# A change to a kernel

A Trainium2 kernel in raw Bass. Each change is traced through the code before it is run; then its result is given, and at the end why.

## The inputs

From the reference program:

~~~python
D_MODEL = 2048
BATCH = 1
SEQ = 256
DEPTH = 1
N_MEM = 256
MLA_HEADS = 16
QK_NOPE_DIM = 128
QK_ROPE_DIM = 64
V_HEAD_DIM = 128
KV_LORA_RANK = 512
QK_HEAD_DIM = QK_NOPE_DIM + QK_ROPE_DIM
SOFTMAX_SCALE = QK_HEAD_DIM ** -0.5
ROPE_THETA = 10000.0
Q_BLOCK = 128
LRU_WIDTH = D_MODEL
LRU_BLOCKS = 16
LRU_BLOCK_DIM = LRU_WIDTH // LRU_BLOCKS
LRU_CONV_WIDTH = 4
LRU_C = 8.0
X_HEADS = 4
X_HEAD_DIM = 128
D_FF = 5632
FFN_CONV_WIDTH = 3
EPS = 1e-6
Q_COLS = MLA_HEADS * QK_HEAD_DIM
IN_SIZES = (Q_COLS, KV_LORA_RANK, QK_ROPE_DIM, LRU_WIDTH, LRU_WIDTH, D_MODEL, D_MODEL)
IN_COLS = sum(IN_SIZES)
IN_SPLIT_IDX = tuple(int(v) for v in np.cumsum(IN_SIZES)[:-1])
kernel_name = "hybrid_mla_rglru_gated_merge_layer"
~~~

The reference program's inputs, by name, type and shape:

~~~text
x: float32 [1, 256, 2048]
mem: float32 [1, 256, 2048]
positions: int32 [1, 256]
g_pre_mix: float32 [1, 2048]
g_post_mix: float32 [1, 2048]
w_in: float32 [1, 2048, 11840]
g_ckv: float32 [1, 512]
w_ukv: float32 [1, 512, 4096]
w_o_mla: float32 [1, 2048, 2048]
w_conv_lru: float32 [1, 4, 2048]
b_conv_lru: float32 [1, 2048]
w_rg: float32 [1, 16, 128, 128]
b_rg: float32 [1, 16, 128]
w_ig: float32 [1, 16, 128, 128]
b_ig: float32 [1, 16, 128]
lru_lambda: float32 [1, 2048]
w_o_lru: float32 [1, 2048, 2048]
w_out: float32 [1, 2048, 2048]
g_pre_x: float32 [1, 2048]
g_post_x: float32 [1, 2048]
g_mem: float32 [1, 2048]
w_cq: float32 [1, 2048, 512]
w_ck: float32 [1, 2048, 512]
w_cv: float32 [1, 2048, 512]
w_co: float32 [1, 512, 2048]
g_pre_ffn: float32 [1, 2048]
g_post_ffn: float32 [1, 2048]
w_up: float32 [1, 2048, 11264]
w_fconv: float32 [1, 3, 11264]
b_fconv: float32 [1, 11264]
w_down: float32 [1, 5632, 2048]
~~~

## The kernel

This version passes the check below. Parts that the changes do not touch are left out, as marked.

~~~python
from contextlib import ExitStack
import concourse.bass as bass
from concourse import mybir
F32 = mybir.dt.float32
F32R = mybir.dt.float32r
I32 = mybir.dt.int32
ALU = mybir.AluOpType
ACT = mybir.ActivationFunctionType
AX = mybir.AxisListType.X
P = 128
D = 2048
T = 256
KT = D // P
HEADS, NOPE, ROPE = 16, 128, 64
QH = NOPE + ROPE
RANK = 512
# ... lines 17 to 20 left out
GROUPS = [(0, 16), (16, 16), (32, 12)]
EPS = 1e-6
SLOTS = 4
LEAD = 2
# ... lines 25 to 28 left out
OFF_GL = OFF_GM + D
# ... lines 30 to 39 left out
SCALE = QH ** -0.5
TERMS = [(0, 0), (1, 0), (0, 1)]
XSCALE = 128 ** -0.5
# ... lines 43 to 68 stand in the diff
    def __init__(self, after, trips, ends, crosses=True, twice=()):
        self.trips, self.ends, self.n = trips, ends, len(ends)
        self.p0 = after.p_end if after else 0
        self.t0 = after.t_end if after else 0
        self.g0 = after.g_end if after else 0
        self.x0 = after.x_end if after else 0
        self.used, self.done, g = [], [], 0
# ... lines 76 to 79 left out
        self.steps, self.tiles = g, sum(ends)
        self.p_end = self.p0 + self.n * trips
        self.t_end = self.t0 + self.tiles * trips
        self.g_end = self.g0 + self.steps * trips
        self.x_end = self.x0 + (self.tiles * trips if crosses else 0)
        self.twice = (after.twice if after else []) + [self.p0 + c for c in twice]
# ... lines 86 to 92 left out
    def g(self, i, off):
        return i * self.steps + self.g0 + off
    def landed(self, i, c):
        at = self.p0 + c
# ... lines 97 to 120 left out
for _half in range(2):
    PH_GL.append(Phase(PH_OL[-1] if PH_OL else PH_LRU, 1, [0] * 12, twice=GL_FIRST[_half]))
    PH_OL.append(Phase(PH_GL[-1], 1, [0] * 8))
PH_WO = Phase(PH_OL[-1], 4, [0] * 4)
PH_CK = Phase(PH_WO, 1, [0, 2, 0, 2])
PH_CQ = Phase(PH_CK, 1, [0, 2, 0, 2])
PH_CV = Phase(PH_CQ, 1, [0, 2, 0, 2])
PH_CO = Phase(PH_CV, 1, [0] * 4)
# ... lines 129 to 138 stand in the diff
    def w3(ap):
        return ap.rearrange("(k p) c -> p k c", p=P)
    w_in, w_ukv, w_om, w_ol, w_out = (w3(a[n][0]) for n in ("w_in", "w_ukv", "w_o_mla", "w_o_lru", "w_out"))
    w_ck, w_cv, w_cq, w_co = (w3(a[n][0]) for n in ("w_ck", "w_cv", "w_cq", "w_co"))
    w_up, w_dn = w3(a["w_up"][0]), w3(a["w_down"][0])
# ... lines 144 to 149 left out
    with ExitStack() as ctx:
# ... lines 151 to 155 left out
        wsp = sb("wsp", [P, SLOTS, 2, 2048], F32R)
        hsp = sb("hsp", [P, KT, 2 * T], F32R)
# ... lines 158 to 162 left out
        cols_in = sb("cols_in", [P, KT + KT * T])
# ... lines 164 to 171 left out
        st = sb("st", [P, 96])
        eps = sb("eps", [P, 1])
        nst = sb("nst", [P, 4, 20])
        ps = ctx.enter_context(nc.psum_tensor("ps", [P, 8, 512], F32))
# ... lines 176 to 178 left out
        a_tok = big_a[:, :, :].rearrange("p (m k) t -> p m (k t)", m=2)
        b_tok = big_b[:, :, :].rearrange("p (m k) t -> p m (k t)", m=2)
        out_sb = raw[:, 0:2, :]
        x3_tok, y_tok = a_tok, b_tok
        h_forms = nc.alloc_sbuf_tensor_at("h_forms", [P, 4, 4, 2, P], F32R, offset=cols_in_at + 4 * KT)
        sums = nc.dram_tensor("sums", (len(SUMS), P, 1024), F32, kind="Internal").ap()
        x3_kept = nc.dram_tensor("x3_kept", (P, 2, D), F32, kind="Internal").ap()
        g_row, sq_junk = raw[:, 2, :], raw[:, 3, :]
        LAST = [slice(D - 512 + h * T, D - 512 + (h + 1) * T) for h in range(2)]
# ... lines 188 to 215 left out
        UR, UC = [s(0), s(1), s(4), s(5)], [s(2), s(3), s(6), s(7)]
# ... lines 217 to 221 left out
        hi_done, lo_done, gemm_step = sem("hi_done"), sem("lo_done"), sem("gemm_step")
        cross_done, tile_out = sem("cross_done"), sem("tile_out")
# ... lines 224 to 260 left out
        up_ready, up_bias, up_conv, gelu_done, hid_out, hid_hi, hid_lo = (
            sem(n) for n in ("up_ready", "up_bias", "up_conv", "gelu_done", "hid_out", "hid_hi", "hid_lo"))
        dn_done, y_out, g_in = sem("dn_done"), sem("y_out"), sem("g_in")
        x3_spilled, x3_back = sem("x3_spilled"), sem("x3_back")
        y_kept, fm_raw, fm_hi, fm_lo, sums_step, sums_made, q1_out, dn_out = (
            sem(n) for n in ("y_kept", "fm_raw", "fm_hi", "fm_lo", "sums_step", "sums_made", "q1_out", "dn_out"))
        h_form_raw, h_form_hi, h_form_lo, gl_q1, gl_done, gl_out, gl_gate, ol_done, ol_out = (
            sem(n) for n in ("h_form_raw", "h_form_hi", "h_form_lo", "gl_q1", "gl_done", "gl_out", "gl_gate", "ol_done", "ol_out"))
        fin_sq, fin_out, y_half, y_part, y_gain, fin_scale, fin_diag, fin_mm, fin_first = (
            sem(n) for n in ("fin_sq", "fin_out", "y_half", "y_part", "y_gain", "fin_scale", "fin_diag", "fin_mm", "fin_first"))
# ... lines 271 to 282 left out
        def quarter(b):
            return slice(b * 512, (b + 1) * 512)
        half = RANK + ROPE
        def dn_plain_bank(h, m, b):
            return 4 * h + 2 * m + b
        def free_step(ph, c):
            return ph.g(0, ph.used[c - SLOTS]) if c >= SLOTS else ph.g0
        def load_cols(eng, n):
            k, count = X_GROUPS[n]
            cols = slice(KT + k * T if n else 0, KT + (k + count) * T)
            eng.dma_start(cols_in[:, cols], a["x_cols"][:, cols]).then_inc(x_in[n], 16)
        def load_rows(eng, m):
            eng.dma_start(a_tok[:, m, :], x_tok[:, m, :]).then_inc(x_rows_in[m], 16)
        def load_half(eng, c, k):
            eng.dma_start(raw[:, c, k * half:(k + 1) * half], w_in[:, 2 * c + k, OFF_CKV:OFF_LX]).then_inc(
                landed[c] if k else first_in[c], 16)
        def xst(h, n):
            at = 64 + 8 * h + 2 * n
            return st[:, at:at + 2]
        def col(base, m):
            return par[:, bass.ds(m + base, 1)]
        def piece_size(ph, i, c):
            if ph is PH_A:
# ... lines 306 to 311 stand in the diff
            return 2048
        block = ctx.enter_context(nc.Block())
        def rounds(eng, ph, body, first_apart=False, last_apart=False):
            first, n = int(first_apart), ph.trips - last_apart
            if first_apart:
                body(0)
            if n - first == 1:
                body(first)
            else:
                with eng.Fori(first, n) as i:
                    body(i)
            if last_apart:
                body(ph.trips - 1)
        @block.sync
        def _(sp):
            def piece(ph, i, c, k, cols, src):
                if not isinstance(i, int) or ph.p(i, c) >= SLOTS:
                    sp.wait_ge(lo_done, ph.p(i, c) - SLOTS + 1)
                slot = (ph.p0 + c) % SLOTS
                dst = raw[:, slot, 0:k * cols].rearrange("p (k c) -> p k c", k=k)
                sp.dma_start(dst, src).then_inc(landed[slot], 16)
# ... lines 333 to 335 left out
            def plain(ph, w, base=0):
# ... lines 337 to 388 left out
            def first_blocks(ph, c, w, k, c0):
                slot = (ph.p0 + c) % SLOTS
                sp.wait_ge(lo_done, ph.p(0, c) - SLOTS + 1)
                sp.dma_start(raw[:, slot, 512:1024], w[:, k, c0 + 512:c0 + 1024]).then_inc(landed[slot], 16)
                sp.dma_start(raw[:, slot, 1024:2048], w[:, k + 1, c0:c0 + 1024]).then_inc(landed[slot], 16)
            def made_sums(ph, c, at):
                slot = (ph.p0 + c) % SLOTS
                sp.wait_ge(lo_done, ph.p(0, c) - SLOTS + 1)
                sp.wait_ge(sums_step, sums_ready(at))
                sp.dma_start(raw[:, slot, 0:1024], sums[at]).then_inc(landed[slot], 16)
            for h in range(2):
                for c, (kind, pair) in enumerate(GL_PLAN[h]):
                    c0, k = OFF_GL + 1024 * h, 2 * pair
# ... lines 402 to 409 left out
            for p in range(16):
                k, c0 = 2 * (p % 8), (p // 8) * 1024
                piece(PH_WO, p // 4, p % 4, 2, 1024, w_out[:, k:k + 2, c0:c0 + 1024])
            plain(PH_CK, w_ck)
            plain(PH_CQ, w_cq)
            plain(PH_CV, w_cv)
            for c in range(4):
                piece(PH_CO, 0, c, 1, D, w_co[:, c:c + 1, :])
            for n, ((f0, fn), up, dn) in enumerate(zip(GROUPS, PH_UP, PH_DN)):
                def up_cols(i):
# ... lines 420 to 440 stand in the diff
                sp.wait_ge(fin_out, count)
                sp.dma_start(out_tok[:, m, cols], out_sb[:, m, cols]).then_inc(out_stored, 16)
            for b in range(4):
                store(0, quarter(b), b + 1)
            for b in range(1, 4):
                store(1, quarter(b), 4 + b)
            sp.wait_ge(out_stored, 16 * 9)
        @block.tensor
        def _(pe):
            last_in = {}
            def enter(ph, banks):
                need = max([last_in[b] + 1 for n, b in enumerate(banks)
                            if b in last_in and last_in[b] > ph.t0 + n - len(banks)] or [0])
                if need:
                    pe.wait_ge(tile_out, need)
                for n, b in enumerate(banks):
                    last_in[b] = ph.t_end - len(banks) + n
            def claim(ph, i, j, back=4):
                if not isinstance(i, int) or ph.t(i, j) >= back:
                    pe.wait_ge(tile_out, ph.t(i, j) + 1 - back)
            def arrive(ph, i, c):
                pe.wait_ge(lo_done, ph.p(i, c) + 1)
# ... lines 463 to 518 left out
            def rows_mm(bank, src, k, m, c, cols, first, last):
                for t, (part, low) in enumerate(TERMS):
                    mm = pe.matmul(ps[:, bank, :], src[:, k, low * T + m * P:low * T + (m + 1) * P], wsp[:, c, part, cols],
                                   start=(first and t == 0), stop=(last and t == 2))
                return mm
# ... lines 524 to 545 left out
            for c in range(8):
                slot = c % SLOTS
                wv = [wsp[:, slot, part, 0:2 * half].rearrange("p (k c) -> p k c", k=2) for part in range(2)]
                for k in range(2):
                    x = hsp[:, 2 * c + k, :]
                    first, last = (c, k) == (0, 0), (c, k) == (7, 1)
# ... lines 552 to 793 left out
            for p in range(16):
# ... lines 795 to 797 left out
                pair = (2 * (p % 8), 2 * (p % 8) + 1)
# ... lines 799 to 885 left out
            def turn_x3(m, ks):
                for k in ks:
# ... lines 888 to 893 left out
                    bank, n = X3_AT[k]
# ... lines 895 to 916 left out
            for n, ((f0, fn), up, dn) in enumerate(zip(GROUPS, PH_UP, PH_DN)):
# ... lines 918 to 920 left out
                def up_round(i, first=False):
                    def x3_ready(k):
                        if k == 2:
                            turn_x3(1, range(4, 8))
                        if k in (6, 10):
                            for m in range(2):
                                turn_x3(m, range(k + 2, k + 6))
                        pe.wait_ge(x3_lo, k + 1)
                    def rr_sum():
                        pe.wait_ge(diag_made, 2)
                        for m in range(2):
                            mm = pe.matmul(ps[:, 4, m * P:(m + 1) * P], ones[:, :], diag[m], start=True, stop=True)
                        mm.then_inc(rr_mm, 1)
                    if first:
                        high_first(up, 0)
                    for c in range(2):
                        wide_piece(up, i, c, asp, x3_ready if first else None, paced=first, skip=2 if first and c == 0 else 0)
                    wide_piece(up, i, 2, asp)
                    if first:
                        rr_sum()
                    wide_piece(up, i, 3, asp)
# ... lines 942 to 945 left out
                else:
                    rounds(pe, up, up_round)
                def dn_half(h):
                    q1, q6, q7, q5 = (4 * (1 - h) + b for b in range(4))
                    def x_mm(c, k, m, b, first=False, last=False):
                        at = (k % 2) * 1024 + b * 512
                        return rows_mm(dn_plain_bank(h, m, b), hsp, k, m, c % SLOTS, slice(at, at + 512), first, last)
                    def block(k, m):
# ... lines 954 to 968 stand in the diff
                        if c == firsts[0] and 2 * n + h:
                            pe.wait_ge(dn_out, 16 * n + 8 * h)
                        if c == mine[0]:
                            for m in range(2):
                                if h == 0:
                                    pe.wait_ge(tile_out, up.t_end - 2 + 2 * m)
# ... lines 975 to 977 left out
                        elif c == mine[-1]:
                            for m in range(2):
                                for b in range(2):
                                    for k in (k0, k1):
                                        mm = x_mm(c, k, m, b, last=(k == k1))
                                    if (m, b) != (1, 1):
                                        mm.then_inc(dn_done, 1)
# ... lines 985 to 989 left out
                        elif kind == "first":
                            form_mm(q1, block(k0, 0), slot, 1, c == firsts[0], c == firsts[-1])
                            form_mm(dn_plain_bank(h, 0, 1), block(k1, 0), slot, 3, False, False)
                            mm = form_mm(dn_plain_bank(h, 0, 0), form(pair, 3), slot, 2, False, False)
                        else:
                            first, last = c == mades[0], c == mades[-1]
                            form_mm(q5, form(pair, 1), slot, 0, first, last)
                            form_mm(q7, form(pair, 0), slot, 1, first, last)
# ... lines 998 to 1044 stand in the diff
                pe.matmul(ps[:, 1, 0:T], diag[0], yg[:, 1, 0:T], start=False, stop=True).then_inc(fin_mm, 1)
        @block.scalar
        def _(act):
            def root(n, out_, in_, scale=1.0):
                act.wait_ge(var_ready, n)
                act.activation(out_, in_, ACT.Sqrt, scale=scale).then_inc(root_ready, 1)
            def hi(ph, i, c):
                p0 = ph.p0 + c
                if isinstance(i, int) and ph.p(i, c) >= PIECES:
                    return
                if c >= SLOTS and c - SLOTS < ph.n:
                    act.wait_ge(gemm_step, ph.g(i, ph.used[c - SLOTS]))
                elif isinstance(i, int) and i and ph.n == SLOTS:
                    act.wait_ge(gemm_step, ph.g(i - 1, ph.used[c]))
                elif not isinstance(i, int) or ph.g(i, 0) > 0:
                    act.wait_ge(gemm_step, ph.g(i, 0))
                act.wait_ge(landed[p0 % SLOTS], ph.landed(i, c))
                n = piece_size(ph, i, c)
                act.activation(wsp[:, p0 % SLOTS, 0, 0:n], raw[:, p0 % SLOTS, 0:n], ACT.Copy).then_inc(hi_done, 1)
            def cross(ph, i, j, slot=None, bank=None, scaled=None, scale=1.0):
                slot = j % 4 if slot is None else slot
                bank = j % 4 if bank is None else bank
                act.wait_ge(gemm_step, ph.g(i, ph.done[j]))
                if not isinstance(i, int) or ph.t(i, j) >= 3:
                    act.wait_ge(tile_out, ph.t(i, j) - 2)
# ... lines 1070 to 1085 left out
            def half_high(c, k):
                act.wait_ge(landed[c] if k else first_in[c], 16)
                cols = slice(k * half, (k + 1) * half)
# ... lines 1089 to 1251 left out
            def made_high(ph, c, at):
                slot = (ph.p0 + c) % SLOTS
                act.wait_ge(gemm_step, free_step(ph, c))
                act.wait_ge(landed[slot], ph.landed(0, c))
                act.wait_ge(sums_made, at + 1)
                act.activation(wsp[:, slot, 0, :], raw[:, slot, :], ACT.Copy).then_inc(hi_done, 1)
            def first_high(ph, c):
                slot = (ph.p0 + c) % SLOTS
                act.wait_ge(gemm_step, free_step(ph, c))
                act.wait_ge(landed[slot], ph.landed(0, c))
                act.activation(wsp[:, slot, 0, 512:2048], raw[:, slot, 512:2048], ACT.Copy).then_inc(hi_done, 1)
# ... lines 1263 to 1440 left out
            for n, ((f0, fn), up, dn) in enumerate(zip(GROUPS, PH_UP, PH_DN)):
                def up_round(i, first=False, formed=None):
# ... lines 1443 to 1453 left out
                    def pair(v):
# ... lines 1455 to 1464 left out
                    for e in range(2):
                        act.wait_ge(up_conv, i * 4 + 2 * f0 + e + 1)
                        act.activation(UC[e], UC[e], ACT.Gelu_apprx_tanh).then_inc(gelu_done, 1)
                    if not first:
                        hi(up, i, 5)
                    pair(1)
                    bias(1)
                    for e in range(2):
# ... lines 1473 to 1530 stand in the diff
            act.wait_ge(y_half, 2)
            y_square(1, LAST[1], 48)
            act.wait_ge(fin_sq, 9)
            act.wait_ge(var_ready, 10)
            act.activation(st[:, 5:6], st[:, 48:49], ACT.Sqrt, scale=1.0 / D, bias=st[:, 51:52]).then_inc(root_ready, 1)
            act.wait_ge(fin_scale, 1)
            act.activation(diag[0], ident[:, :], ACT.Copy, scale=st[:, 27:28]).then_inc(fin_diag, 1)
# ... lines 1538 to 1544 left out
        def _(dve):
            own = Tally(dve, dve_self)
            def lo(ph, i, c):
                p0 = ph.p0 + c
                if isinstance(i, int) and ph.p(i, c) >= PIECES:
                    return
                dve.wait_ge(hi_done, ph.p(i, c) + 1)
                n, slot = piece_size(ph, i, c), p0 % SLOTS
                dve.tensor_tensor(wsp[:, slot, 1, 0:n], raw[:, slot, 0:n], wsp[:, slot, 0, 0:n].bitcast(F32),
                                  ALU.subtract).then_inc(lo_done, 1)
            def add(ph, i, j, dst, slot=None, bank=None):
                slot = j % 4 if slot is None else slot
                bank = j % 4 if bank is None else bank
# ... lines 1558 to 1588 left out
            def half_low(c, k):
                dve.wait_ge(hi_done if k else first_hi, c + 1)
                cols = slice(k * half, (k + 1) * half)
# ... lines 1592 to 1671 left out
            def q_out(ph, i):
                low, high = slice(0, 64), slice(64, P)
# ... lines 1674 to 1853 left out
            def sums_rest(ph, c):
                first, made = (raw[:, (ph.p0 + at) % SLOTS, :] for at in (c, c + 1))
                for at in (c, c + 1):
                    dve.wait_ge(landed[(ph.p0 + at) % SLOTS], ph.landed(0, at))
                own.link(dve.tensor_tensor(made[:, 1024:1536], made[:, 0:512], first[:, 1024:1536], ALU.add))
                dve.tensor_tensor(made[:, 1536:2048], made[:, 1024:1536], first[:, 1536:2048], ALU.add).then_inc(sums_made, 1)
            def first_low(ph, c):
                slot = (ph.p0 + c) % SLOTS
                dve.wait_ge(hi_done, ph.p(0, c) + 1)
                dve.tensor_tensor(wsp[:, slot, 1, 512:2048], raw[:, slot, 512:2048], wsp[:, slot, 0, 512:2048].bitcast(F32),
                                  ALU.subtract).then_inc(lo_done, 1)
# ... lines 1865 to 2036 left out
            def x3_add(m, b, cols=None, done=None):
                cols = quarter(b) if cols is None else cols
# ... lines 2039 to 2087 left out
            for part in range(2):
                cols = slice(part * 1024, part * 1024 + 1024)
# ... lines 2090 to 2100 left out
            before_end = None
            for n, ((f0, fn), up, dn) in enumerate(zip(GROUPS, PH_UP, PH_DN)):
                n0 = own.n
                def up_round(i, first=False, formed=None, between=None):
# ... lines 2105 to 2107 left out
                    def unit(v):
# ... lines 2109 to 2111 left out
                        for e in range(2):
                            m = i * 2 + f0 + e + v * FT
                            dve.wait_ge(up_bias, i * 4 + 2 * f0 + 2 * v + e + 1)
                            buf, src = UC[2 * v + e], UR[2 * v + e]
                            own.mark(dve.scalar_tensor_tensor(out=buf[:, 1:T], in0=src[:, 0:T - 1], scalar=col(W_F + P, m),
                                                              in1=buf[:, 1:T], op0=ALU.mult, op1=ALU.add))
                        for e in range(2):
                            m = i * 2 + f0 + e + v * FT
                            dve.wait_ge(dve_self, own.now() - 1 + e)
                            buf, src = UC[2 * v + e], UR[2 * v + e]
# ... lines 2122 to 2130 left out
                    if first:
                        v = nst[:, 3, 8:10]
                        dve.wait_ge(x3_sq, 2)
                        dve.tensor_scalar(v, v, 1.0 / D, EPS, ALU.mult, ALU.add).then_inc(var_ready, 1)
# ... lines 2135 to 2147 left out
                    if not first:
                        lo(up, i, 4)
                        lo(up, i, 5)
                    sums(1)
                    unit(1)
                    for e in range(2):
                        dve.wait_ge(hid_hi, i * 2 + f0 + e + 1)
                        m = hsp[:, bass.ds(i * 2 + e, 1), :].rearrange("p a t -> p (a t)")
# ... lines 2156 to 2178 stand in the diff
                    else:
                        v, w, q1 = V_SUM, W_SUM, Q1_KEPT
                    dve.tensor_tensor(v, q1, q6, ALU.add).then_inc(dn_out, 1)
                    if n:
                        dve.tensor_tensor(y_at(h, 0, 0), y_at(h, 0, 0), q5, ALU.add).then_inc(dn_out, 1)
                        dve.tensor_tensor(y_at(h, 1, 0), y_at(h, 1, 0), q5, ALU.add).then_inc(dn_out, 1)
                        dve.wait_ge(dn_out, done + 1)
                        dve.tensor_tensor(w, v, q7, ALU.add).then_inc(dn_out, 1)
                    else:
                        dve.wait_ge(dn_out, done + 1)
                        dve.tensor_tensor(w, v, q7, ALU.add).then_inc(dn_out, 1)
                        dve.tensor_tensor(y_at(h, 0, 0), q5, v, ALU.subtract).then_inc(dn_out, 1)
                        dve.wait_ge(dn_out, done + 2)
                        dve.tensor_tensor(y_at(h, 1, 0), q5, w, ALU.subtract).then_inc(dn_out, 1)
                def plain_out(h, n=n, dn=dn, y_at=y_at):
                    dve.wait_ge(dn_out, 16 * n + 8 * h + 4)
                    if n:
                        for (m, b), kept, op in (((0, 1), Q1_KEPT, ALU.add), ((0, 0), V_SUM, ALU.subtract),
                                                 ((1, 0), W_SUM, ALU.subtract), ((1, 1), W_SUM, ALU.add)):
# ... lines 2198 to 2235 stand in the diff
                else:
                    ins.then_inc(done, 1)
            def scale_rows(nv, root_, r0, t, r):
# ... lines 2239 to 2241 left out
            def fin(m, cols):
                dve.scalar_tensor_tensor(out=out_sb[:, m, cols], in0=yg[:, m, cols], scalar=st[:, 26 + m:27 + m],
                                         in1=x3_tok[:, m, cols], op0=ALU.mult, op1=ALU.add).then_inc(fin_out, 1)
# ... lines 2245 to 2279 stand in the diff
            own.mark(dve.tensor_tensor(y[1], y[1], ps[:, 7, T:2 * T], ALU.add))
            dve.wait_ge(y_half, 1)
            own.mark(dve.tensor_tensor(yg[:, 1, LAST[0]], y[0], g_row[:, LAST[0]], ALU.mult))
            dve.wait_ge(dn_done, n_dn + 9)
# ... lines 2284 to 2289 left out
            dve.wait_ge(fin_sq, 9)
# ... lines 2291 to 2299 left out
        def _(pool):
# ... lines 2301 to 2325 left out
            pool.wait_ge(tile_out, PH_UKV.t_end)
# ... lines 2327 to 2330 left out
            def weight_sums(first, last):
                def block(at, k, b):
                    c0, k0 = SUMS[at]
                    w = w_in if at < GL_SUMS else w_dn
                    return w[:, k0 + k, c0 + b * 512:c0 + b * 512 + 512]
                def step():
                    sums_done[0] += 16 * 2 * (last - first)
                    pool.wait_ge(sums_step, sums_done[0])
                for at in range(first, last):
                    for e in range(2):
                        pool.dma_start(sums[at][:, e * 512:e * 512 + 512], block(at, 0, 0)).then_inc(sums_step, 16)
                step()
                for at in range(first, last):
# ... lines 2344 to 2350 stand in the diff
                for e in range(2):
                    pool.wait_ge(y_act, i * 2 + e + 1)
                    pool.wait_ge(lru_scan, i * 2 + e + 1)
# ... lines 2354 to 2365 left out
                    pool.tensor_tensor(SQT[e], SQT[e], IG[e], ALU.mult).then_inc(lru_a, 1)
                assert own.n == n0 + 6
            rounds(pool, PH_LRU, lru, first_apart=True)
# ... lines 2369 to 2375 stand in the diff
                    pool.wait_ge(fm_lo, pair + 4 * n)
                pool.wait_ge(hid_out, pair * 4 + (16 * n + 2))
                f7_f5, f6, f3 = (FORM[:, a * P:b * P] for a, b in ((0, 2), (2, 3), (3, 4)))
# ... lines 2379 to 2384 left out
            for n, ((f0, fn), up) in enumerate(zip(GROUPS, PH_UP)):
                def up_round(i):
                    for e in range(2):
                        done = i * 2 + f0 + e
                        pool.wait_ge(gelu_done, done + 1)
                        pool.wait_ge(up_conv, i * 4 + 2 * f0 + 2 + e + 1)
                        if not isinstance(i, int) or f0:
                            pool.wait_ge(hid_lo, i * 2 + f0)
                        pool.tensor_tensor(HID[e], UC[e], UC[2 + e], ALU.mult).then_inc(hid_out, 1)
                def up_pair(r):
                    own.n, own.off = n0 + 8 * n, r * 2
# ... lines 2396 to 2407 stand in the diff
          (W_CONV, "w_conv_lru"), (B_RG, "b_rg"), (B_IG, "b_ig"), (LAM, "lru_lambda"), (G_CKV, "g_ckv"), (B_F, "b_fconv")]
def kernel(**inputs):
# ... lines 2410 to 2417 left out
    for at, name in TABLES:
        cols = np.asarray(inputs[name][0]).reshape(-1, P).T
# ... lines 2420 to 2423 left out
    for name in ("x", "mem"):
        cols = np.asarray(inputs[name][0]).T.reshape(KT, P, T).transpose(1, 0, 2)
# ... lines 2426 to 2436 left out
~~~

## The check

Each version is built for the chip and then run in the instruction-level simulator with its race detector on. The run must end, and the outputs must be finite and agree with the reference within bounds. A version can fail by a data race, a semaphore race, a deadlock, NaN or inf, wrong values, a read of memory that it has not written, or a refusal by the build. The simulator fills memory that was never written with NaN and refuses most reads of bytes that still belong to an earlier tile.

## Change 1, to the kernel above

~~~diff
--- before.py
+++ after.py
@@ -43,26 +43,34 @@
 Q_ORDER = [1, 2, 0]
 DN_HALF = [("plain", 1), ("plain", 3), ("first", 0), ("made", 0), ("first", 2), ("made", 2),
            ("plain", 5), ("first", 4), ("made", 4), ("first", 6), ("made", 6), ("plain", 7)]
-DN_PLAN = DN_HALF + DN_HALF
+DN_LAST = [[("plain", 1), ("plain", 3), ("first", 0), ("made", 0), ("first", 2), ("made", 2),
+            ("first", 4), ("made", 4), ("plain", 5)],
+           [("single", 0), ("single", 1), ("plain", 1), ("plain", 2), ("plain", 3), ("plain", 4), ("plain", 5)]]
+DN_PLANS = [[(kind, pair, h) for h in range(2) for kind, pair in halves[h]] for halves in ([DN_HALF] * 2, [DN_HALF] * 2, DN_LAST)]
 GL_PLAN = [[("plain", 0), ("plain", 2), ("plain", 4), ("first", 1), ("made", 1), ("first", 3),
             ("made", 3), ("first", 5), ("made", 5), ("first", 7), ("made", 7), ("plain", 6)],
            [("plain", 0), ("plain", 2), ("first", 1), ("made", 1), ("first", 3), ("made", 3),
             ("plain", 4), ("first", 5), ("made", 5), ("first", 7), ("made", 7), ("plain", 6)]]
 GL_FIRST, GL_MADE = ([[c for c, (kind, _) in enumerate(plan) if kind == name] for plan in GL_PLAN] for name in ("first", "made"))
-DN_FIRST, DN_MADE = ([c for c, (kind, _) in enumerate(DN_PLAN) if kind == name] for name in ("first", "made"))
+DN_FIRST, DN_MADE = ([[c for c, (kind, _, _) in enumerate(plan) if kind == name] for plan in DN_PLANS] for name in ("first", "made"))
+DN_ENTRIES = [[[c for c, (_, _, half) in enumerate(plan) if half == h] for h in range(2)] for plan in DN_PLANS]
+def dn_last_made(n, h):
+    return [c for c in DN_MADE[n] if c in DN_ENTRIES[n][h]][-1]
 NEG = -1e30
 G_PRE_MIX, G_POST_MIX, G_PRE_X, G_POST_X, G_MEM, G_PRE_FFN, G_POST_FFN, B_CONV = range(0, 128, 16)
 W_CONV, B_RG, B_IG, LAM, G_CKV = 128, 192, 208, 224, 240
 W_F, B_F = 256, 640
 SUMS = [(OFF_GL + 1024 * h, 2 * GL_PLAN[h][c][1]) for h in range(2) for c in GL_MADE[h]]
 GL_SUMS = len(SUMS)
-for _f0, _count in GROUPS[:2]:
-    SUMS += [(1024 * (c // 12), _f0 + 2 * DN_PLAN[c][1]) for c in DN_MADE]
-SUM_BATCHES = [(0, 3), (3, 6), (6, 8), (8, 11), (11, 14), (14, 16), (16, 19), (19, 22), (22, 24)]
+DN_SUMS = {}
+for _n in (2, 0, 1):
+    DN_SUMS[_n] = len(SUMS)
+    SUMS += [(1024 * DN_PLANS[_n][c][2], GROUPS[_n][0] + 2 * DN_PLANS[_n][c][1]) for c in DN_MADE[_n]]
+SUM_BATCHES = [(0, 3), (3, 6), (6, 8), (8, 11), (11, 14), (14, 17), (17, 19), (19, 22), (22, 25), (25, 27)]
 def gl_sum(h, c):
     return len(GL_MADE[0]) * h + GL_MADE[h].index(c)
 def dn_sum(n, c):
-    return GL_SUMS + len(DN_MADE) * n + DN_MADE.index(c)
+    return DN_SUMS[n] + DN_MADE[n].index(c)
 def sums_ready(at):
     return 16 * 4 * [last for first, last in SUM_BATCHES if first <= at < last][0]
 class Phase:
@@ -129,10 +137,8 @@
 PH_UP, PH_DN, _last = [], [], PH_CO
 for _first, _count in GROUPS:
     PH_UP.append(Phase(_last, _count // 2, [0, 2, 0, 2]))
-    if _count % 16 == 0:
-        PH_DN.append(Phase(PH_UP[-1], 1, [0] * 24, twice=DN_FIRST))
-    else:
-        PH_DN.append(Phase(PH_UP[-1], _count // 4, [0] * 4))
+    _n = len(PH_DN)
+    PH_DN.append(Phase(PH_UP[-1], 1, [0] * len(DN_PLANS[_n]), twice=DN_FIRST[_n]))
     _last = PH_DN[-1]
 PIECES = _last.p_end
 def build(nc, a, out):
@@ -306,6 +312,8 @@
                 return 2 * (RANK + ROPE) if c < ph.n else 8 * QH
             if ph is PH_Q0 and c < ph.n:
                 return 8 * QH
+            if ph is PH_DN[2] and c < ph.n and DN_PLANS[2][c][0] == "single":
+                return 1024
             last = isinstance(i, int) and i == ph.trips - 1
             if (ph is PH_Q and not (last and c >= ph.n)) or (ph is PH_UKV and last and c >= ph.n):
                 return 8 * QH
@@ -420,21 +428,18 @@
                     for c in range(4):
                         wide(up, i, c, w_up, i * T + f0 * P + (0 if c < 2 else DFF))
                 rounds(sp, up, up_cols)
-                def dn_rows(i):
-                    for c in range(4):
-                        piece(dn, i, c, 1, D, w_dn[:, bass.ds(i * 4 + f0 + c, 1), :])
-                if fn == 16:
-                    for c in range(24):
-                        (kind, pair), c0 = DN_PLAN[c], (c // 12) * 1024
-                        k = f0 + 2 * pair
-                        if kind == "plain":
-                            piece(dn, 0, c, 2, 1024, w_dn[:, k:k + 2, c0:c0 + 1024])
-                        elif kind == "first":
-                            first_blocks(dn, c, w_dn, k, c0)
-                        else:
-                            made_sums(dn, c, dn_sum(n, c))
-                else:
-                    rounds(sp, dn, dn_rows)
+                for c, (kind, pair, h) in enumerate(DN_PLANS[n]):
+                    c0 = 1024 * h
+                    if kind == "single":
+                        piece(dn, 0, c, 1, 1024, w_dn[:, f0 + pair:f0 + pair + 1, c0:c0 + 1024])
+                        continue
+                    k = f0 + 2 * pair
+                    if kind == "plain":
+                        piece(dn, 0, c, 2, 1024, w_dn[:, k:k + 2, c0:c0 + 1024])
+                    elif kind == "first":
+                        first_blocks(dn, c, w_dn, k, c0)
+                    else:
+                        made_sums(dn, c, dn_sum(n, c))
             sp.wait_ge(lo_done, PIECES)
             sp.dma_start(g_row, a["g_post_ffn"].to_broadcast([P, D])).then_inc(g_in, 16)
             def store(m, cols, count):
@@ -954,15 +959,15 @@
                         return lambda low: hsp[:, k, low * T + m * P:low * T + (m + 1) * P]
                     def form(pair, f):
                         return lambda low: forms[:, pair // 2, f, low, :]
-                    mine = range(12 * h, 12 * h + 12)
-                    firsts, mades = ([c for c in mine if c in kept] for kept in (DN_FIRST, DN_MADE))
+                    mine = DN_ENTRIES[n][h]
+                    firsts, mades = ([c for c in mine if c in kept[n]] for kept in (DN_FIRST, DN_MADE))
                     for c in mine:
-                        (kind, pair), slot = DN_PLAN[c], c % SLOTS
+                        (kind, pair, _), slot = DN_PLANS[n][c], c % SLOTS
                         k0, k1 = 2 * pair, 2 * pair + 1
                         arrive(dn, 0, c)
                         if kind != "made":
                             pe.wait_ge(hid_lo, f0 + k1 + 1)
-                        if c == 12:
+                        if c == mine[0] and h:
                             pe.wait_ge(dn_out, 16 * n + 4)
                         if kind == "first":
                             pe.wait_ge(fm_lo, 4 * n + pair // 2 + 1)
@@ -998,47 +1003,54 @@
                             form_mm(q6, form(pair, 2), slot, 2, first, last)
                             mm = form_mm(dn_plain_bank(h, 1, 1), block(2 * pair + 1, 1), slot, 3, False, False)
                         mm.then_inc(gemm_step, 1)
-                if fn == 16:
-                    dn_half(0)
+                dn_half(0)
+                if n < 2:
                     dn_half(1)
                     continue
-                def dn_mm(c, k, m, b, first, last):
-                    return rows_mm(4 * m + b, hsp, k, m, c, quarter(b), first, last)
-                pe.wait_ge(dn_out, 16 * n)
-                for k in range(fn - 4):
-                    i, c = k // 4, k % 4
-                    arrive(dn, i, c)
-                    pe.wait_ge(hid_lo, f0 + k + 1)
-                    for m in (1, 0):
-                        if k == 0 and m == 0:
-                            pe.wait_ge(tile_out, up.t_end)
-                        for b in range(4):
-                            mm = dn_mm(c, k, m, b, k == 0, False)
+                def tail_mm(c, k, m, b, first=False, last=False, cols=None, bank=None):
+                    single = DN_PLANS[2][c][0] == "single"
+                    at = (0 if single else (k % 2) * 1024) + b * 512
+                    if cols is None:
+                        return rows_mm(dn_plain_bank(1, m, b), hsp, k, m, c % SLOTS, slice(at, at + 512), first, last)
+                    for t, (part, low) in enumerate(TERMS):
+                        mm = pe.matmul(ps[:, bank, 0:T], hsp[:, k, low * T + m * P:low * T + (m + 1) * P],
+                                       wsp[:, c % SLOTS, part, at + cols * T:at + cols * T + T],
+                                       start=(first and t == 0), stop=(last and t == 2))
+                    return mm
+                def tiles(c):
+                    kind, pair, _ = DN_PLANS[2][c]
+                    return [pair] if kind == "single" else [2 * pair, 2 * pair + 1]
+                mine = DN_ENTRIES[2][1]
+                pe.wait_ge(dn_out, 16 * n + 4)
+                for c in mine[:-SLOTS]:
+                    arrive(dn, 0, c)
+                    for k in tiles(c):
+                        for m in range(2):
+                            for b in range(2):
+                                mm = tail_mm(c, k, m, b, first=(c == mine[0]))
                     mm.then_inc(gemm_step, 1)
-                i, last_ks = dn.trips - 1, range(fn - 4, fn)
-                for cs in ((0,), (1,), (2, 3)):
+                held = mine[-SLOTS:]
+                for cs in (held[0:1], held[1:2], held[2:4]):
                     for c in cs:
-                        arrive(dn, i, c)
-                        pe.wait_ge(hid_lo, f0 + last_ks[c] + 1)
-                    for b in range(4):
+                        arrive(dn, 0, c)
+                    for b in range(2):
                         for c in cs:
-                            mm = dn_mm(c, last_ks[c], 0, b, False, c == 3)
-                        if c == 3:
+                            for k in tiles(c):
+                                mm = tail_mm(c, k, 0, b, last=(k == fn - 1))
+                        if cs[-1] == held[-1]:
                             mm.then_inc(dn_done, 1)
-                for b in range(3):
-                    for c, k in enumerate(last_ks):
-                        mm = dn_mm(c, k, 1, b, False, c == 3)
-                    mm.then_inc(dn_done, 1)
+                for c in held:
+                    for k in tiles(c):
+                        mm = tail_mm(c, k, 1, 0, last=(k == fn - 1))
+                mm.then_inc(dn_done, 1)
+                pe.wait_ge(dn_out, 16 * n + 8)
                 for h in range(2):
-                    if h:
-                        pe.wait_ge(y_out, 1)
-                    for c, k in enumerate(last_ks):
-                        for t, (part, low) in enumerate(TERMS):
-                            mm = pe.matmul(ps[:, 0 if h else 7, 0:T], hsp[:, k, low * T + P:low * T + 2 * P], wsp[:, c, part, LAST[h]],
-                                           start=(h == 1 and c == 0 and t == 0), stop=(c == 3 and t == 2))
+                    for c in held:
+                        for k in tiles(c):
+                            mm = tail_mm(c, k, 1, 1, first=(h == 1 and k == tiles(held[0])[0]), last=(k == fn - 1),
+                                         cols=h, bank=0 if h else 7)
                     mm.then_inc(dn_done, 1)
                 pe.wait_ge(x3_back, 16)
-                pe.wait_ge(y_out, 2)
                 pe.matmul(ps[:, 1, 0:T], ident[:, :], x3_tok[:, 1, 0:T], start=True, stop=False)
                 pe.wait_ge(y_gain, 1)
                 pe.wait_ge(fin_diag, 1)
@@ -1473,58 +1485,55 @@
                         act.wait_ge(hid_out, i * 2 + f0 + e + 1)
                         act.activation(hsp[:, bass.ds(i * 2 + e, 1), 0:T].rearrange("p a t -> p (a t)"), HID[e],
                                        ACT.Copy).then_inc(hid_hi, 1)
-                if fn == 16:
-                    up_round(0, first=(n == 0))
-                    if n == 0:
-                        act.wait_ge(x3_spilled, 16)
-                    up_round(1, formed=0)
-                    with act.Fori(1, up.trips // 2) as r:
-                        up_round(r * 2)
-                        up_round(r * 2 + 1, formed=r)
-                else:
-                    act.wait_ge(gemm_step, PH_DN[1].g_end)
-                    act.dma_start(a_tok, x3_kept).then_inc(x3_back, 16)
-                    rounds(act, up, up_round)
+                up_round(0, first=(n == 0))
+                if n == 0:
+                    act.wait_ge(x3_spilled, 16)
+                up_round(1, formed=0)
+                with act.Fori(1, up.trips // 2) as r:
+                    up_round(r * 2)
+                    up_round(r * 2 + 1, formed=r)
                 def q1_keep(h):
-                    act.wait_ge(gemm_step, dn.g(0, dn.used[12 * h + 10]))
+                    act.wait_ge(gemm_step, dn.g(0, dn.used[dn_last_made(n, h)]))
                     if h:
                         act.wait_ge(dn_out, 16 * n + 8)
                     kept = y_tok[:, 0, 1024 * h + 512:1024 * h + 1024] if n == 0 else Q1_KEPT
                     act.activation(kept, ps[:, 4 * (1 - h), :], ACT.Copy).then_inc(q1_out, 1)
-                def dn_round(i):
-                    for c in range(4):
-                        hi(dn, i, c + LEAD)
-                if fn == 16:
-                    for c in range(LEAD, 24 + LEAD):
-                        if c in DN_FIRST:
-                            first_high(dn, c)
-                        elif c in DN_MADE:
-                            made_high(dn, c, dn_sum(n, c))
-                        else:
-                            hi(dn, 0, c)
-                        if c in (12, 24):
-                            q1_keep(c // 24)
-                else:
-                    rounds(act, dn, dn_round, last_apart=True)
+                for c in range(LEAD, dn.n + LEAD):
+                    if c in DN_FIRST[n]:
+                        first_high(dn, c)
+                    elif c in DN_MADE[n]:
+                        made_high(dn, c, GL_SUMS + len(DN_MADE[0]) * n + DN_MADE[n].index(c))
+                    else:
+                        hi(dn, 0, c)
+                    for h in range(2):
+                        if set(DN_ENTRIES[n][h]) & set(DN_MADE[n]) and c == dn_last_made(n, h) + 2:
+                            q1_keep(h)
+                    if n == 2 and c == dn_last_made(2, 0) + SLOTS:
+                        act.wait_ge(gemm_step, dn.g(0, dn.used[dn_last_made(2, 0)]))
+                        act.dma_start(a_tok, x3_kept).then_inc(x3_back, 16)
             act.wait_ge(lo_done, PIECES)
             act.activation(st[:, 95:96], ones[:, 0:1], ACT.Sqrt)
             def y_square(m, cols, at):
                 act.activation(sq_junk[:, cols], y_tok[:, m, cols], ACT.Square, accum_out=st[:, at:at + 1]).then_inc(fin_sq, 1)
-            for b in range(4):
-                act.wait_ge(y_out, b + 1)
-                y_square(0, quarter(b), 40 + b)
-            root(9, st[:, 4:5], st[:, 2:3])
             rest = [eps[:, :], st[:, 49:50], st[:, 54:55], st[:, 55:56], st[:, 51:52]]
             def y_rest(b):
-                act.wait_ge(fin_sq, 5 + b)
+                act.wait_ge(fin_sq, (3, 4, 7, 8)[b])
                 if b:
                     act.wait_ge(y_part, b)
                 act.activation(rest[b + 1], st[:, 44 + b:45 + b], ACT.Identity, scale=1.0 / D, bias=rest[b]).then_inc(
                     var_ready if b == 3 else y_part, 1)
-            for b in range(3):
-                act.wait_ge(y_out, 4 + b + 1)
-                y_square(1, quarter(b), 44 + b)
-                y_rest(b)
+            for at, (m, b) in enumerate([(0, 0), (0, 1), (1, 0), (1, 1)]):
+                act.wait_ge(dn_out, 16 * 2 + 4 + at + 1)
+                y_square(m, quarter(b), 40 + 4 * m + b)
+            y_rest(0)
+            y_rest(1)
+            for b in (2, 3):
+                act.wait_ge(y_out, b - 1)
+                y_square(0, quarter(b), 40 + b)
+            root(9, st[:, 4:5], st[:, 2:3])
+            act.wait_ge(y_out, 3)
+            y_square(1, quarter(2), 46)
+            y_rest(2)
             act.wait_ge(y_half, 1)
             y_square(1, LAST[0], 47)
             y_rest(3)
@@ -2156,23 +2165,18 @@
                         dve.tensor_tensor(m[:, T:2 * T], HID[e], m[:, 0:T].bitcast(F32), ALU.subtract).then_inc(hid_lo, 1)
                     assert own.n == base[0] + 4
                 base = [own.n]
-                if fn == 16:
-                    up_round(0, first=(n == 0), between=before_end)
-                    up_round(1, formed=0)
-                    with dve.Fori(1, up.trips // 2) as r:
-                        up_round(r * 2)
-                        up_round(r * 2 + 1, formed=r)
-                else:
-                    up_round(0, between=before_end)
-                    with dve.Fori(1, up.trips) as i:
-                        up_round(i)
+                up_round(0, first=(n == 0), between=before_end)
+                up_round(1, formed=0)
+                with dve.Fori(1, up.trips // 2) as r:
+                    up_round(r * 2)
+                    up_round(r * 2 + 1, formed=r)
                 own.n, own.off = base[0] + 4 * up.trips, 0
                 def y_at(h, m, b):
                     return y_tok[:, m, 1024 * h + 512 * b:1024 * h + 512 * b + 512]
                 def products_out(h):
                     _, q6, q7, q5 = (ps[:, 4 * (1 - h) + b, :] for b in range(4))
                     done = 16 * n + 8 * h
-                    dve.wait_ge(gemm_step, dn.g(0, dn.used[12 * h + 10]))
+                    dve.wait_ge(gemm_step, dn.g(0, dn.used[dn_last_made(n, h)]))
                     dve.wait_ge(q1_out, 2 * n + h + 1)
                     if n == 0:
                         v, w, q1 = V_SUM, y_at(h, 1, 1), y_at(h, 0, 1)
@@ -2198,38 +2202,35 @@
                             dve.tensor_tensor(y_at(h, m, b), y_at(h, m, b), kept, op).then_inc(y_kept, 1)
                     for at, (m, b) in enumerate([(0, 0), (0, 1), (1, 0), (1, 1)]):
                         if at == 3:
-                            dve.wait_ge(gemm_step, dn.g(0, dn.used[12 * h + 11]))
+                            dve.wait_ge(gemm_step, dn.g(0, dn.used[DN_ENTRIES[n][h][-1]]))
                         else:
                             dve.wait_ge(dn_done, 6 * n + 3 * h + at + 1)
                         if n and at == 0:
                             dve.wait_ge(y_kept, 4 * h + 4)
                         y = y_at(h, m, b)
                         dve.tensor_tensor(y, y, ps[:, dn_plain_bank(h, m, b), :], ALU.add).then_inc(dn_out, 1)
-                if fn == 16:
-                    for c in range(LEAD, 24 + LEAD):
-                        if c == 15:
-                            plain_out(0)
-                        if c in DN_FIRST:
-                            sums_rest(dn, c)
-                            first_low(dn, c)
-                        else:
-                            lo(dn, 0, c)
-                        if c in (12, 24):
-                            products_out(c // 24)
-                    before_end = plain_out
-                    continue
-                def dn_y(m, b):
-                    dve.wait_ge(dn_done, 6 * n + 4 * m + b + 1)
-                    y, src = y_tok[:, m, b * 512:(b + 1) * 512], ps[:, 4 * m + b, :]
-                    dve.tensor_tensor(y, y, src, ALU.add).then_inc(y_out, 1)
-                with dve.Fori(0, dn.trips - 1) as i:
-                    for c in range(4):
-                        lo(dn, i, c + LEAD)
-                lo(dn, dn.trips - 1, 2)
-                lo(dn, dn.trips - 1, 3)
+                for c in range(LEAD, dn.n + LEAD):
+                    if c == DN_ENTRIES[n][1][0] + 3:
+                        plain_out(0)
+                    if c in DN_FIRST[n]:
+                        sums_rest(dn, c)
+                        first_low(dn, c)
+                    else:
+                        lo(dn, 0, c)
+                    for h in range(2):
+                        if set(DN_ENTRIES[n][h]) & set(DN_MADE[n]) and c == dn_last_made(n, h) + 2:
+                            products_out(h)
+                before_end = plain_out
+            def dn_y(m, b):
+                dve.wait_ge(dn_done, 16 + 2 * m + b - 2)
+                y, src = y_tok[:, m, b * 512:(b + 1) * 512], ps[:, dn_plain_bank(1, m, b - 2), :]
+                dve.tensor_tensor(y, y, src, ALU.add).then_inc(y_out, 1)
             def gain(m, b, done=None):
                 cols = quarter(b)
-                dve.wait_ge(y_out, 4 * m + b + 1)
+                if b < 2:
+                    dve.wait_ge(dn_out, 16 * 2 + 4 + 2 * m + b + 1)
+                else:
+                    dve.wait_ge(y_out, 2 * m + b - 1)
                 ins = dve.tensor_tensor(yg[:, m, cols], y_tok[:, m, cols], g_row[:, cols], ALU.mult)
                 if done is None:
                     own.mark(ins)
@@ -2245,35 +2246,31 @@
             def c1(n):
                 return st[:, n:n + 1]
             def y_norm(nv, total):
-                dve.wait_ge(fin_sq, 4)
+                dve.wait_ge(fin_sq, 6)
                 own.link(dve.tensor_reduce(total, st[:, 40:44], AX, ALU.add))
                 dve.tensor_scalar(c1(2), total, 1.0 / D, EPS, ALU.mult, ALU.add).then_inc(var_ready, 1)
                 own.link(dve.tensor_scalar(nv, total, -0.5 / D, -0.5 * EPS, ALU.mult, ALU.add))
             dve.wait_ge(lo_done, PIECES)
-            dn_y(0, 0)
-            dn_y(0, 1)
             dve.wait_ge(g_in, 16)
             gain(0, 0)
+            gain(0, 1)
+            gain(1, 0, y_gain)
+            gain(1, 1)
             dn_y(0, 2)
-            gain(0, 1)
+            gain(0, 2)
             dn_y(0, 3)
-            gain(0, 2)
             y_norm(c1(52), c1(50))
             gain(0, 3)
             dve.wait_ge(root_ready, 9)
             dve.wait_ge(x3_back, 16)
             own.link(scale_rows(c1(52), c1(4), c1(6), c1(8), c1(26)))
-            dn_y(1, 0)
-            gain(1, 0, y_gain)
             fin(0, quarter(0))
             fin(0, quarter(1))
-            dn_y(1, 1)
-            gain(1, 1)
+            dn_y(1, 2)
+            gain(1, 2)
             fin(0, quarter(2))
             fin(0, quarter(3))
-            dn_y(1, 2)
-            gain(1, 2)
-            n_dn = 6 * (len(GROUPS) - 1)
+            n_dn = 16 + 3 - 8
             dve.wait_ge(dn_done, n_dn + 8)
             y = [y_tok[:, 1, LAST[h]] for h in range(2)]
             dve.tensor_tensor(y[0], y[0], ps[:, 7, 0:T], ALU.add).then_inc(y_half, 1)
@@ -2344,7 +2341,7 @@
                     pool.dma_start(sums[at][:, 0:512], block(at, 0, 1), accum_op=ALU.add).then_inc(sums_step, 16)
                     pool.dma_start(sums[at][:, 512:1024], block(at, 1, 0), accum_op=ALU.add).then_inc(sums_step, 16)
                 step()
-            for batch in SUM_BATCHES[:3]:
+            for batch in SUM_BATCHES[:4]:
                 weight_sums(*batch)
             n0 = own.n
             def y_mult(i):
@@ -2369,7 +2366,7 @@
             y_mult(PH_LRU.trips - 1)
             own.n, own.off = n0 + 6 * PH_LRU.trips, 0
             pool.wait_ge(gemm_step, PH_GL[1].g_end)
-            for batch in SUM_BATCHES[3:]:
+            for batch in SUM_BATCHES[4:]:
                 weight_sums(*batch)
             def form_sums(n, pair):
                 if not isinstance(pair, int) or 4 * n + pair:
@@ -2396,12 +2393,9 @@
                     up_round(r * 2)
                     form_sums(n, r)
                     up_round(r * 2 + 1)
-                if fn == 16:
-                    up_pair(0)
-                    with pool.Fori(1, up.trips // 2) as r:
-                        up_pair(r)
-                else:
-                    rounds(pool, up, up_round)
+                up_pair(0)
+                with pool.Fori(1, up.trips // 2) as r:
+                    up_pair(r)
 NAMES = ["x", "mem", "g_post_mix", "w_in", "w_ukv", "w_o_mla", "w_rg", "w_ig", "w_o_lru", "w_out",
          "g_post_x", "w_cq", "w_ck", "w_cv", "w_co", "g_post_ffn", "w_up", "w_down"]
 TABLES = [(G_PRE_MIX, "g_pre_mix"), (G_PRE_X, "g_pre_x"), (G_MEM, "g_mem"), (G_PRE_FFN, "g_pre_ffn"), (B_CONV, "b_conv_lru"),
~~~

### Trace

**Step 1, hunks in order.**
- Plans: `DN_PLANS` per group, with `DN_LAST` for group 2 (9 pieces, then 7). `DN_SUMS` is laid out in group order 2, 0, 1, with new `SUM_BATCHES`.
- Phases: every `PH_DN` has one trip. Group 2 has 16 pieces.
- `piece_size`: a "single" piece is 1024 wide.
- SP: one loop over plan entries replaces the two branches.
- PE `dn_half`: per-plan `mine`. The tail is rewritten with banks 4..7, then 7 and 0 for the LAST columns, using `dn_done`, `dn_out` and `x3_back`.
- ACT: paired up rounds for group 2 too, moved `x3_back` DMA, `q1_keep` by `dn_last_made`, reordered squares.
- DVE: paired rounds for group 2, `products_out` and `plain_out(0)` now run with n = 2, `dn_y` and `gain` thresholds, `y_norm`, `n_dn`.
- Pool: four sum batches early; `up_pair` for every group.

**Step 2, sum indices.** GL has 4 made pieces per half, so `GL_SUMS` = 8. `DN_MADE` has 8, 8 and 3 entries. `DN_SUMS` = {2: 8, 0: 11, 1: 19}, 27 in all, and the batches cover 0..27 without a gap. Each sum gives four increments of 16, so `16 * 4 * last` matches. ACT passes `GL_SUMS + len(DN_MADE[0]) * n + ...` rather than `dn_sum`: is that a mismatch? `made_high` uses it only in `act.wait_ge(sums_made, at + 1)`, and DVE raises `sums_made` in execution order: 8 for GL, 16 after group 0, 24 after group 1, 27 after group 2. Group 2 waits for 25, 26, 27, which is right.

**Step 3, slots and single pieces.** Group 2 has 16 pieces, a multiple of 4, so `c % SLOTS` on PE agrees with SP as long as `p0` is a multiple of 4, which the printed phase sizes keep. "single" pieces are c = 9 and 10; SP writes `raw[:, slot, 0:1024]`, ACT and DVE convert 1024 columns, and PE reads `at` = 0 or 512 plus 512. No unwritten column is read. The c = 16 and 17 calls return through `ph.p(i, c) >= PIECES`.

**Step 4, PE tail.** Half 0 uses plain banks 0..3 and product banks 4..7. The tail starts on banks 4..7 after `pe.wait_ge(dn_out, 16 * n + 4)` = 36, the fourth increment of `products_out(0)`. That function itself waited on `q1_out` 5, so ACT's read of bank 4 is covered. Pieces 9, 10 and 11 give tiles 0, 1, 2, 3; the held pieces 12..15 give 4..11. All twelve tiles occur once. `start` is set at c = 9 for each bank, `stop` at k = 11. For h = 1 bank 0 starts at k = 4, and the earlier part of those columns is in `ps[:, 7, T:2*T]`, which DVE adds separately. Banks 0 and 1 are reused after `pe.wait_ge(dn_out, 16 * n + 8)` = 40, which follows all four plain reads. The numbers hold.

**Step 5, `dn_done`.** Groups 0 and 1 give 12; half 0 of group 2 gives 13, 14, 15. The tail gives 16 and 17 (m = 0), 18 (m = 1, b = 0), 19 and 20. `dn_y` waits for 16, 17, 18; `n_dn` = 11 gives 19 and 20. Correct.

**Step 6, `x3_back`.** ACT issues it at c = 11 after `gemm_step` reaches `used[7]`, the last reader of the forms. Do `V_SUM`, `W_SUM` or `Q1_KEPT` lie in `a_tok`, with DVE reading them at c = 12? Their definitions are left out. In the earlier version the same DMA followed only `PH_DN[1].g_end`, while `plain_out(1)` could still be reading them, which suggests another buffer. This stays unresolved.

**Step 7, squares.** `fin_sq` order is (0,0), (0,1), (1,0), (1,1), (0,2), (0,3), (1,2), LAST 0, LAST 1. `y_rest` waits for 3, 4, 7, 8 and `y_norm` for 6. Each threshold covers its operands. The `dn_out` waits of 37..40 match the four plain additions.

**Step 8, `plain_out(0)` with n = 2.** This call is new for n = 2. Its first part, under `if n:`, is
`dve.tensor_tensor(y_at(h, m, b), y_at(h, m, b), kept, op).then_inc(y_kept, 1)`
four times, writing y (0,1), (0,0), (1,0), (1,1). Its second part reads those same tiles again and adds `ps`. Between the two stands
`if n and at == 0: dve.wait_ge(y_kept, 4 * h + 4)`.

The semaphore's values are these.
- n = 1, h = 0: 0 to 4, waits for 4. It holds until all four finish.
- n = 1, h = 1: 4 to 8, waits for 8. It holds as well.
- n = 2, h = 0: 8 to 12, waits for 4. The value is already at least 8, so the wait passes at once.

The threshold has no term in n; it needs 12.

**Step 9, does anything else order the pairs?** The waits in the second part are `dve.wait_ge(dn_done, 6 * n + 3 * h + at + 1)` = 13, 14, 15 and `gemm_step` for piece 8. PE raises both from its half 0 matmuls, which wait on `lo_done`, `fm_lo`, `hid_lo`, `tile_out` and `dn_out` 32, and never on `y_kept`. The opening wait, `dn_out` 36, precedes the four writes. So no semaphore orders the write of y (0,0) with its read and rewrite at `at == 0`, and the other three tiles are in the same position.

**Step 10, does program order on Vector suffice?** The Trainium skill's Vector engine page says the drain between Vector instructions does not make a same-engine read after write safe, and that a semaphore is needed by the compiler's rule. It also reports that one intervening Vector operation removed the stale read in its measurements, and two operations do stand between here. That is an observation about stale values, not an ordering. This kernel waits on its own increments at such places (`dve.wait_ge(dn_out, done + 1)` before reading `v`, `own.link`), even where an instruction stands between. The four pairs are therefore unordered accesses to SBUF, although values would probably come out right.

**Step 11, remaining places.** `Q1_KEPT` is rewritten by ACT after `gemm_step` for piece 7, and PE took `dn_out` 32 before piece 2, so the group 1 reader has finished. Pool's `up_pair` uses r = 0..2 for three forms, and `fm_lo` waits 9, 10, 11 match pairs 0, 2, 4. No cyclic wait appears: DVE reaches c = 9 with pieces 0..7 converted, and c = 12 with piece 8 converted.

**Step 12, weighing.** The plan, sums and `dn_done` counts are consistent. The stale `y_kept` threshold is certain on every schedule, since the count is already 8 when 4 is asked for. The detector is expected to report the `y_tok` tiles written by the kept additions and then read by the plain additions in group 2. The unresolved `x3_back` placement would be the same class of fault. The forecast is a data race.

Verdict before the run: it fails with a data race (chance of passing: 8 in 100).

### Result

The version failed with a data race.

~~~text
RaceCondition: Single-core race (core 0)
READ(cols_in) without proper synchronization with prior op WRITE(cols_in) which is DVE instruction #1554, but this READ is only synchronized with DVE instructions through #1550.
Prior Instruction I-12595 : DVE TensorTensor out=[dt.float32@cols_in_set+16:[[4112, 128], [1, 512]]] in=[dt.float32@cols_in_set+16:[[4112, 128], [1, 512]], dt.float32@scr_set+2048:[[4096, 128], [1, 512]]] op=AluOpType.subtract  update:S[y_kept]++1
Current Instruction I-12600 : DVE TensorTensor wait:S[y_kept]>=4 out=[dt.float32@cols_in_set+16:[[4112, 128], [1, 512]]] in=[dt.float32@cols_in_set+16:[[4112, 128], [1, 512]], dt.float32@ps_set:[[4096, 128], [1, 512]]] op=AluOpType.add  update:S[dn_out]++1
~~~

## Why change 1 failed

Another version passed the same check. Against the failing version:

~~~diff
--- before.py
+++ after.py
@@ -1524,6 +1524,8 @@
                     var_ready if b == 3 else y_part, 1)
             for at, (m, b) in enumerate([(0, 0), (0, 1), (1, 0), (1, 1)]):
                 act.wait_ge(dn_out, 16 * 2 + 4 + at + 1)
+                if m:
+                    act.wait_ge(fin_sq, b + 1)
                 y_square(m, quarter(b), 40 + 4 * m + b)
             y_rest(0)
             y_rest(1)
@@ -2206,7 +2208,7 @@
                         else:
                             dve.wait_ge(dn_done, 6 * n + 3 * h + at + 1)
                         if n and at == 0:
-                            dve.wait_ge(y_kept, 4 * h + 4)
+                            dve.wait_ge(y_kept, 8 * (n - 1) + 4 * h + 4)
                         y = y_at(h, m, b)
                         dve.tensor_tensor(y, y, ps[:, dn_plain_bank(h, m, b), :], ALU.add).then_inc(dn_out, 1)
                 for c in range(LEAD, dn.n + LEAD):
~~~

`plain_out` updates four `y_at` tiles from the kept products (`y_kept`), then adds PSUM to them. One wait, `dve.wait_ge(y_kept, 4 * h + 4)`, separates the parts. `y_kept` rises only under `if n`: 4 and 8 after the two halves of group 1. In the earlier kernel `plain_out` was never called with n = 2 (group 2's first up round only received group 1's function as `between=before_end`), so thresholds 4 and 8 fitted exactly. The change calls `plain_out(0)` with n = 2, where the count goes from 8 to 12 but the wait still asks for 4, and passes at once.

I-12595 is the subtract into tile (0,0). I-12600 reads that tile and carries `wait:S[y_kept]>=4`; no printed wait covers #1554. This rule, that a Vector read with no explicit drain before it needs a wait covering the earlier Vector write, is applied by the message and supported by the Vector page.

The repair `8 * (n - 1) + 4 * h + 4` gives 4, 8 and 12. It is a cure, since 12 is reached only when all four updates finish.

On a chip (not run) harm is unclear: the Vector page says the drain does not make such a read safe, yet one intervening Vector operation removed the stale read in its measurements, and two stand between here.

The `fin_sq` waits concern a different overlap, in `sq_junk`.

The trace in hindsight. The forecast was right. Step 8 decided it: "it needs 12", with the wait at 4 and the count already 8. Step 9 ruled out other orders; its PE list partly rests on left-out lines. The recount of sums, slots, `dn_done` and `dn_out` agrees.

Step 7 checked the statistics but missed that `y_square(1, quarter(b), ...)` rewrites the `sq_junk[:, cols]` that `y_square(0, quarter(b), ...)` wrote. The earlier kernel ordered these through `root(9, ...)`, which followed DVE's `fin_sq` wait. The passing version adds `act.wait_ge(fin_sq, b + 1)`; no printed run reports that pair.

Step 6's doubt rested on left-out definitions. The message puts the subtracted product in `scr_set`, and the passing version shows the same `x3_back` placement meets the check.

To carry over. When a helper with a cumulative semaphore wait is called for one more loop group, recompute the threshold against the count already reached. When accumulating squares are reordered, check that their shared junk output is still ordered.
